# A change to a kernel

A Trainium2 kernel in raw Bass. Each change is traced through the code before it is run; then its result is given, and at the end why.

## The inputs

From the reference program:

~~~python
D_MODEL = 1024
BATCH = 1
SEQ = 512
DEPTH = 1
CHUNK = 64
N_MIXERS = 3
N_LAYERS_A = len(range(0, DEPTH, N_MIXERS))
N_LAYERS_B = len(range(1, DEPTH, N_MIXERS))
N_LAYERS_C = len(range(2, DEPTH, N_MIXERS))
RMS_EPS = 1e-6
D_FF = 4 * D_MODEL
CONV_W = 4
GDN_DK = 128
GDN_DV = 128
GDN_HEADS = D_MODEL // GDN_DK
GDN_QK = GDN_HEADS * GDN_DK
GDN_V = GDN_HEADS * GDN_DV
GDN_CONV_CH = 2 * GDN_QK + GDN_V
GDN_IN = GDN_CONV_CH + GDN_V + 2 * GDN_HEADS
S5_GROUP = 16
S5_GROUPS = D_MODEL // S5_GROUP
S5_STATE = 64
M2_INNER = 2 * D_MODEL
M2_HEAD_DIM = 64
M2_HEADS = M2_INNER // M2_HEAD_DIM
M2_GROUPS = 8
M2_HPG = M2_HEADS // M2_GROUPS
M2_STATE = 128
M2_BC = M2_GROUPS * M2_STATE
M2_CONV_CH = M2_INNER + 2 * M2_BC
M2_IN = M2_INNER + M2_CONV_CH + M2_HEADS
HEAD_DIM = 64
CONV_HEADS = 4
ATTN_HEADS = 8
SGU_HEADS = 4
CONV_W_2 = CONV_HEADS * HEAD_DIM
ATTN_W = ATTN_HEADS * HEAD_DIM
SGU_W = SGU_HEADS * HEAD_DIM
D_MIX = CONV_W_2 + ATTN_W + SGU_W
CONV_WIDTH = 3
def setup_inputs(seed=0):
    out = dict(first_inputs(seed))
    for name, value in second_inputs(seed + 1).items():
        if name != "x":
            out[name + "_2"] = value
    return out
def setup_inputs(seed=0):
    import zlib
    import numpy as np
    out = dict(_drawn_inputs(seed))
    spreads = {}
    factors = {'norm_mlp_g': 2.73,
     'gdn_o_norm_g': 3.709,
     'q_norm_g_2': 5.472,
     'k_norm_g_2': 7.43,
     'sgu_norm_g_2': 6.456,
     'sgu_b_2': 4.743,
     'norm3_g_2': 35.703}
    for name, (base, spread) in spreads.items():
        noise = np.random.default_rng([zlib.crc32(name.encode()), seed]).standard_normal(out[name].shape)
        drawn = base * np.exp(spread * noise) if base else spread * noise
        out[name] = __import__('jax').numpy.asarray(drawn.astype(out[name].dtype))
    for name, factor in factors.items():
        out[name] = (out[name] * factor).astype(out[name].dtype)
    return out
~~~

## The kernel

This version passes the check below. Parts that the changes do not touch are left out, as marked.

~~~python
from contextlib import ExitStack
import numpy as np
import concourse.bass as bass
from concourse import mybir
ACT = mybir.ActivationFunctionType
ALU = mybir.AluOpType
F32 = mybir.dt.float32
F32R = mybir.dt.float32r
BF16 = mybir.dt.bfloat16
P = 128
T = 512
D = 1024
KT = D // P
H = 8
C = T // P
EPS = 1e-6
LEVELS = 7
FF_GROUPS = 4
PAIRS = 4
TAPS = 4
HD = 64
TAPS2 = 3
LN_EXP = "natural_log_exp_and_others"
NEG = -1e30
U_OUT1 = 4 * H
U_FF1 = U_OUT1 + KT
U_PLE = U_FF1 + 16 * FF_GROUPS
U_ATT = U_PLE + 2
U_CONV = U_ATT + 4 * PAIRS
U_OUT2 = U_CONV + 6
U_FF2 = U_OUT2 + KT
U_GATE = U_FF2 + 16 * FF_GROUPS
U_END = U_GATE + KT
PC = {}
# ... lines 35 to 40 left out
NPAR = _n
ZAT = ((0, 0, 0), (1, 0, T), (2, 0, 2 * T), (1, 3 * P, T + 3 * P))
ZBANK = ((0, T), (T, T), (2 * T, 2 * P))
ZW = 2 * T + 2 * P
CST = 1280
class Unit:
    def __init__(self, const, reg=0, per=0):
        if isinstance(reg, int):
            const, reg, per = const + reg * per, 0, 0
        assert per % 4 == 0
        self.const, self.reg, self.per = const, reg, per
    def plus(self, n):
        return Unit(self.const + n, self.reg, self.per)
    def number(self, n=0):
        return self.const + n if self.per == 0 else self.reg * self.per + (self.const + n)
    def half(self, n=0):
        return self.const // 2 + n if self.per == 0 else self.reg * (self.per // 2) + (self.const // 2 + n)
    def known_below(self, n):
        return self.per == 0 and self.const < n
def build(nc, a, out):
    ctx = ExitStack()
    with ctx:
        def sb(name, shape, dt=F32):
            return ctx.enter_context(nc.sbuf_tensor(name, shape, dt))
        def bank(name):
            return ctx.enter_context(nc.psum_tensor(name, [P, T], F32))
        def sem(name):
            return ctx.enter_context(nc.semaphore(name))
# ... lines 69 to 80 left out
        def W(n, m=1):
            return work[:, n * T:(n + m) * T]
        def ch(ap, c):
            return ap[:, c * P:(c + 1) * P]
        def c3(ap):
            return ap.rearrange("p (c t) -> p c t", c=C)
        def ch5(ap, n):
            return ap[:, n * T:(n + 1) * T]
        def over_chunks(m):
            return m.unsqueeze(1).broadcast_to([P, C, P])
        def pc(name, n=0):
            lo = {"fn_g": NPAR, "q_g8": NPAR + KT}.get(name) or PC[name][0]
            return par[:, lo + n:lo + n + 1]
# ... lines 94 to 98 left out
        S = W(28)[:, 0:P]
# ... lines 100 to 107 left out
        proj = nc.dram_tensor("proj", (P, KT, T), F32, kind="Internal").ap()
        rows = nc.dram_tensor("rows", (2, C, H, P), F32, kind="Internal").ap()
        s_par, s_x, s_cst, s_wab = sem("params_in"), [sem(f"x_in{n}") for n in range(4)], sem("const_in"), sem("wab_in")
        w_in = [sem(f"weights_in{n}") for n in range(2)]
        hi_done, lo_done, unit_done = sem("hi_done"), sem("lo_done"), sem("unit_done")
        evac = [sem(f"acc_evacuated{n}") for n in range(2)]
        sqs, accs_t, rs_mm, lnd, rst = sem("squares"), sem("sq_sums"), sem("rstd_mm"), sem("ln_done"), sem("rstd_ready")
        hn_done, xh_done, xl_done = sem("hn_done"), sem("xh_done"), sem("xl_done")
        g_act, g_dve, g_pe, g_dma = sem("gate_act"), sem("gate_dve"), sem("gate_pe"), sem("gate_rows_out")
        rows_in, cur_done, conv_st = sem("rows_in"), sem("cur_done"), sem("conv_steps")
        silu_d, ksq_d, kss_mm, kln, krs, kqn = (sem("silu_done"), sem("kq_squared"), sem("kq_sums"), sem("kq_ln"),
# ... lines 119 to 170 left out
        def exists(u):
            return u.per != 0 or u.const < U_END
        def load_unit(sp, n, b):
            if not isinstance(n, int) or n >= 2:
                sp.wait_ge(lo_done, n - 1)
            sp.dma_start(raw[b][:].unsqueeze(1), a["weights"][:, bass.ds(n, 1), :]).then_inc(w_in[b], 16)
        def load_units(sp, first, last):
            with sp.Fori(first // 2, last // 2) as n:
                for b in range(2):
                    load_unit(sp, n * 2 + b, b)
        def split_hi(act, u):
            act.wait_ge(w_in[u.const % 2], u.half(1) * 16)
            if not u.known_below(4):
                act.wait_ge(unit_done, u.number(-3))
            nc.scalar.activation(wh[u.const % 4][:], raw[u.const % 2][:], ACT.Copy).then_inc(hi_done, 1)
        def split_lo(dve, u):
            dve.wait_ge(hi_done, u.number(1))
            if not u.known_below(4):
                dve.wait_ge(unit_done, u.number(-3))
            nc.vector.tensor_tensor(wl[u.const % 4][:], raw[u.const % 2][:], wh[u.const % 4][:].bitcast(F32),
                                    ALU.subtract).then_inc(lo_done, 1)
# ... lines 192 to 208 left out
        def run_unit(pe, u, mh, ml, gate=None, order=range(KT), freed=None):
            for _ in unit_steps(pe, u, mh, ml, gate, order, freed):
                pass
# ... lines 212 to 240 left out
        def pe_gate_steps(pe):
            def mm():
                pe.wait_ge(g_dve, 1)
                for k in range(KT):
                    hi, lo = wh[3][:, k * 16:(k + 1) * 16], wl[3][:, k * 16:(k + 1) * 16]
                    nc.tensor.matmul(ps[1][0:16, :], hi, yh[:, k, :], start=(k == 0), stop=False)
                    nc.tensor.matmul(ps[1][0:16, :], hi, yl[:, k, :], start=False, stop=False)
                    last = nc.tensor.matmul(ps[1][0:16, :], lo, yh[:, k, :], start=False, stop=(k == KT - 1))
                last.then_inc(g_pe, 1)
            def tr():
                pe.wait_ge(g_dve, 2)
                for c in range(C):
                    last = nc.tensor.transpose(ps[2][:, c * 16:(c + 1) * 16], ch(W(22), c)[0:16, :], ident[0:16, 0:16])
                last.then_inc(g_pe, 1)
            def cum():
                pe.wait_ge(g_dve, 5)
                nc.tensor.matmul(ps[3][:, 0:32], tri, small[:, 96:128], start=True, stop=True)
                nc.tensor.matmul(ps[3][:, 32:64], ones, small[:, 96:128], start=True, stop=True).then_inc(g_pe, 1)
            def row():
                pe.wait_ge(g_dve, 8)
                nc.tensor.transpose(ps[4][0:64, 0:P], tabs[:, 0:64], ident).then_inc(g_pe, 1)
            return [mm, tr, cum, row]
        def pe_head_steps(pe, i):
# ... lines 264 to 280 left out
            def level1():
                pe.wait_ge(m0_d, i)
                if not isinstance(i, int) or i > 1:
                    pe.wait_ge(oln, b)
                for c in range(C):
                    last = nc.tensor.transpose(ch(ps[4], c), ch(Mb[0], c), ident)
                last.then_inc(l1_d, 1)
            def x(n):
                def step():
                    pe.wait_ge(m_d, b * 6 + n)
                    pe.wait_ge(t_d, b * 6 + n)
                    for c in range(C):
                        last = nc.tensor.matmul(ch(ps[0], c), ch(Mb[n % 2], c), ch(Ti, c), start=True, stop=True)
                    last.then_inc(x_d, 1)
                return step
# ... lines 296 to 310 left out
            def w():
                pe.wait_ge(tt_d, i * LEVELS)
                for c in range(C):
                    last = nc.tensor.matmul(ch(ps[1], c), ch(kb, c), ch(TT, c), start=True, stop=True)
                last.then_inc(w_d, 1)
# ... lines 316 to 332 left out
            def os(c):
                def step():
                    pe.wait_ge(vn_d, b * 4 + c + 1)
                    if c < C - 1:
                        nc.tensor.matmul(ps[4][:, 0:P], ch(kd, c), ch(vn, c), start=True, stop=True).then_inc(su_d, 1)
                    if c == 0 and (not isinstance(i, int) or i > 1):
                        pe.wait_ge(o1_d, b)
                    last = nc.tensor.matmul(ch(ps[5], c), ch(vn, c), ch(qkd, c), start=(c == 0), stop=True)
                    if c == C - 1:
                        last.then_inc(o_d, 1)
                return step
            def norm():
                pe.wait_ge(osq_d, i)
                nc.tensor.matmul(ps[4][:], ones, osq, start=True, stop=True).then_inc(oss_d, 1)
            return ([first, level1] + [s for n in range(1, 7) for s in (x(n), tx(n))]
                    + [w] + [s for c in range(C) for s in (v(c), os(c))] + [norm])
        def pe_kq_norm(pe, i, n):
            if n == 0 and (not isinstance(i, int) or i > 0):
                pe.wait_ge(nw_d, i)
                pe.wait_ge(tt_d, i * LEVELS)
            pe.wait_ge(ksq_d, i * 2 + n + 1)
            nc.tensor.matmul(ps[1 + n][:], ones, (sk, sq)[n], start=True, stop=True).then_inc(kss_mm, 1)
        FILL = [4, 2, 2, 1, 2, 1, 2, 1, 2, 1, 2, 1, 2, 1, 0, 1, 1, 0, 1, 0, 1, 0, 2, 2]
        KQ_AT = {18: 0, 19: 1}
        assert sum(FILL) == 4 * KT
        LAST_FILL = [3, 2, 1, 0, 1, 0, 1, 0, 1, 0, 1, 0, 1, 1, 0, 0, 0, 0, 0, 0, 0, 0, 1, 1]
        assert sum(LAST_FILL) == 2 * (KT - 1)
        def pe_out_steps(pe):
# ... lines 361 to 374 left out
            yield
        def pe_gdn(pe, i, head, project, out_steps=None):
            def units():
                for n in range(4):
                    if not head:
                        yield from unit_steps(pe, Unit(n), yh, yl, x_gate if n == 0 else None)
                    else:
                        if n == 0 and isinstance(i, int):
                            pe.wait_ge(xl_done, KT)
                        yield from unit_steps(pe, Unit(n, i, 4), xh, xl)
            todo = units()
            def x_gate(k):
                pe.wait_ge(x_lo, k + 1)
            if head:
                for at, step in enumerate(pe_head_steps(pe, i)):
                    step()
# ... lines 391 to 421 left out
                    def gate(k):
                        pe.wait_ge(xl_done, x0 + k + 1)
# ... lines 424 to 431 left out
                    def gate(k):
                        pe.wait_ge(yl_done, hid_count(base, g) + k + 1)
                run_unit(pe, u, yh, yl, gate, freed=freed if n == KT - 1 else None)
        def hid_count(base, g):
            return (0 if base == U_FF1 else FF_GROUPS * KT) + g * KT
        def rstd_mm(pe, sums):
            pe.wait_ge(accs_t, sums)
            nc.tensor.matmul(ps[0][:], ones, accb, start=True, stop=True).then_inc(rs_mm, 1)
# ... lines 440 to 445 left out
            def vtok():
                u = Unit(U_ATT - 4 + 2, i, 4)
                pe.wait_ge(evac[u.const % 2], u.half(1))
                pe.wait_ge(qk_ln, i * 2)
                for c in range(C):
                    last = nc.tensor.transpose(ch(ps[4], c), ch(vr, c), ident)
                last.then_inc(vt_mm, 1)
            def scores(n):
                rows_ = slice(HD * n, HD * (n + 1))
                def step():
                    if n == 0:
                        pe.wait_ge(qk_n, i * 2)
                    if n > 0 or past:
                        pe.wait_ge(aw_d, b * 2 + n)
                    for kb, (z, at, _) in enumerate(ZAT):
                        nc.tensor.matmul(ps[z][:, at:at + T - kb * P], ch(kn, kb)[rows_, :], qn[rows_, kb * P:],
                                         start=(kb < 3), stop=False, skip_group_check=True)
                    for kb, (z, at, _) in enumerate(ZAT):
                        last = nc.tensor.matmul(ps[z][:, at:at + P], ident, negm, start=False, stop=False,
                                                skip_group_check=True)
                    last.then_inc(z_d, 1)
                return step
            def suffix(n):
                def step():
                    pe.wait_ge(sp_d, b * 2 + n + 1)
                    for kb, (z, at, _) in enumerate(ZAT):
                        for k2 in range(kb, C):
                            at2, w2 = ZAT[k2][2], T - k2 * P
                            last = nc.tensor.matmul(ps[z][:, at + (k2 - kb) * P:at + T - kb * P],
                                                    ntri if k2 == kb else nones, spz[:, at2:at2 + w2],
                                                    start=False, stop=(k2 == C - 1), skip_group_check=True)
                    last.then_inc(lw_d, 1)
                return step
            def attend(n):
                def step():
                    pe.wait_ge(aw_d, b * 2 + n + 1)
                    if n == 0:
                        pe.wait_ge(vt_d, i)
                        if past:
                            pe.wait_ge(al_d, b)
                    for kb, (_, _, at) in enumerate(ZAT):
                        last = nc.tensor.matmul(ps[3][HD * n:HD * (n + 1), kb * P:], ch(vt, kb)[:, HD * n:HD * (n + 1)],
                                                aw[:, at:at + T - kb * P], start=(kb == 0), stop=(kb == C - 1))
                    last.then_inc(av_d, 1)
                return step
            return [vtok, scores(0), suffix(0), attend(0), scores(1), suffix(1), attend(1)]
        def pe_qk_sum(pe, i, n):
            pe.wait_ge(qk_sq, i * 2 + n + 1)
            if not isinstance(i, int) or i > 0:
                pe.wait_ge(qk_ln, i * 2)
                pe.wait_ge(vt_d, i)
            nc.tensor.matmul(ps[5 - n][:], blk, (qs, ks)[n], start=True, stop=True).then_inc(qk_sum, 1)
# ... lines 498 to 511 left out
        ATT_FILL = [0, 8, 4, 0, 8, 4, 8]
        def pe_att(pe, i, head, project):
            normed = not (isinstance(i, int) and i == PAIRS)
            if not head:
                pe.wait_ge(s_cst, 32)
                def gate(k):
                    pe.wait_ge(xl_done, 2 * KT + k + 1)
# ... lines 519 to 531 left out
            def units():
                for n in range(4):
                    yield from unit_steps(pe, Unit(U_ATT + n, i, 4), xh, xl)
            todo, done = units(), 0
            for at, step in enumerate(pe_pair_steps(pe, i)):
                step()
                for _ in range(ATT_FILL[at]):
                    next(todo)
                    done += 1
                    if normed and done in (16, 24):
                        pe_qk_sum(pe, i, done // 8 - 2)
            for _ in todo:
# ... lines 544 to 569 left out
        def mixed_gate(k):
            if k < 2:
                nc.tensor.wait_ge(y_lo, (1, 4)[k])
            elif k == 2:
                nc.tensor.wait_ge(al_d, PAIRS)
            elif k >= 6:
                nc.tensor.wait_ge(y_lo, k - 4)
        def pe_final(pe):
            for n in range(KT):
                def gate(k):
                    pe.wait_ge(xl_done, 4 * KT + k + 1)
                run_unit(pe, Unit(U_GATE + n), xh, xl, gate if n == 0 else None)
                if n == 0:
                    rstd_mm(pe, 4 * KT)
# ... lines 584 to 618 left out
        def act_rstd(act, n, src, dst, scale, bias=0.0):
            act.wait_ge(rs_mm, n)
            nc.scalar.activation(dst, src, ACT.Ln, scale=scale, bias=EPS).then_inc(lnd, 1)
            act.wait_ge(lnd, n)
            nc.scalar.activation(dst, dst, ACT.Exp, scale=-0.5).then_inc(rst, 1)
        def act_silu(act, i, n, buf):
            nc.scalar.activation(buf, buf, ACT.Silu).then_inc(silu_d, 1)
        def act_gate_steps(act):
            def s1():
                act.wait_ge(g_dve, 4)
                nc.scalar.activation(small[:, 64:96], small[:, 0:32], ACT.Abs).then_inc(g_act, 1)
                act.wait_ge(g_act, 2)
                nc.scalar.activation(small[:, 64:96], small[:, 64:96], ACT.Exp, scale=-1.0).then_inc(g_act, 1)
                act.wait_ge(g_act, 3)
                nc.scalar.activation(small[:, 64:96], small[:, 64:96], ACT.Ln, bias=1.0).then_inc(g_act, 1)
                nc.scalar.activation(small[:, 128:160], small[:, 32:64], ACT.Exp, scale=-1.0).then_inc(g_act, 1)
                nc.scalar.activation(small[:, 160:168], par[:, PC["a_log"][0]:PC["a_log"][1]], ACT.Exp).then_inc(g_act, 1)
            def s2():
                act.wait_ge(g_dve, 8)
                nc.scalar.activation(tabs[:, 64:96], tabs[:, 0:32], ACT.Exp).then_inc(g_act, 1)
                nc.scalar.activation(tabs[:, 96:160], tabs[:, 96:160], ACT.Exp).then_inc(g_act, 1)
            def s3():
                act.wait_ge(g_dve, 10)
                act.dma_start(rows.rearrange("s c h t -> (s c h) t"), W(23)[0:64, 0:P]).then_inc(g_dma, 16)
            return s1, s2, s3
        def act_rows(act, i):
            for s, dst in ((0, grow), (1, brow)):
                src = rows[s][:, bass.ds(i, 1), :].rearrange("c a t -> (c a) t").partition_broadcast(P)
                act.dma_start(c3(dst), src).then_inc(rows_in, 16)
        def act_gdn(act, i, head, project):
            b = i - 1
            nonfirst = not isinstance(i, int) or i > 0
            def xcopy(n):
                act.wait_ge(x_d, b * 6 + n)
                if n > 1 or not isinstance(i, int) or i > 1:
                    act.wait_ge(xt_d, b * 6 + n - 1)
                nc.scalar.activation(Xs, ps[0][:], ACT.Copy).then_inc(xs_d, 1)
            def take(n, split=True):
                u = Unit(n, i, 4)
                if split:
                    split_hi(act, u.plus(2))
                act.wait_ge(unit_done, u.number(1))
                if n < 3:
                    if n > 0 or nonfirst:
                        act.wait_ge(conv_st, i * 12 + 4 * n)
                    else:
                        act.wait_ge(zp, 1)
                    nc.scalar.activation(xpad[:, 3:3 + T], acc[u.const % 2][:], ACT.Copy).then_inc(evac[u.const % 2], 1)
                else:
                    nc.scalar.activation(graw, acc[u.const % 2][:], ACT.Copy).then_inc(evac[u.const % 2], 1)
            def normed(first, last):
                for k in range(first, last):
                    act.wait_ge(xr_d, k + 1)
                    nc.scalar.activation(xh[:, k, :], W(11 + k), ACT.Copy, scale=pc("mix_g", k)).then_inc(xh_done, 1)
            if head:
                act.wait_ge(darg_d, i)
                nc.scalar.activation(dec, dec, ACT.Exp).then_inc(dec_d, 1)
                split_hi(act, Unit(1, i, 4))
                if not isinstance(i, int) or i > 1:
                    act.wait_ge(unit_done, Unit(-1, i, 4).number(1))
                    nc.scalar.activation(graw, acc[1][:], ACT.Copy).then_inc(evac[1], 1)
                if not isinstance(i, int) or i > 1:
                    act.wait_ge(qd_d, b)
                act.wait_ge(rows_in, i * 32)
                nc.scalar.activation(eg, grow, ACT.Exp).then_inc(eg_d, 1)
                xcopy(1)
                if project:
                    take(0)
                xcopy(2)
                xcopy(3)
                if project:
                    take(1)
                xcopy(4)
                xcopy(5)
                if project:
                    split_hi(act, Unit(4, i, 4))
                xcopy(6)
                if project:
                    take(2, split=False)
                    act.wait_ge(lt_d, i)
                    act.wait_ge(eg_d, i)
                    act_rows(act, i)
            else:
                s1, s2, s3 = act_gate_steps(act)
                split_hi(act, Unit(2))
                normed(0, 3)
                s1()
                split_hi(act, Unit(3))
                s2()
                split_hi(act, Unit(4))
                normed(3, KT)
                s3()
            if project:
                if head:
                    act_nw(act, i)
                    act_gs(act, i)
                act.wait_ge(conv_st, i * 12 + 4)
                nc.scalar.activation(kc, kc, ACT.Silu).then_inc(silu_d, 1)
                act.wait_ge(conv_st, i * 12 + 8)
                nc.scalar.activation(qc, qc, ACT.Silu).then_inc(silu_d, 1)
                act.wait_ge(silu_d, i * 4 + 2)
                nc.scalar.activation(sk, kc, ACT.Square).then_inc(ksq_d, 1)
                nc.scalar.activation(sq, qc, ACT.Square).then_inc(ksq_d, 1)
                act.wait_ge(conv_st, i * 12 + 12)
                nc.scalar.activation(vc, vc, ACT.Silu).then_inc(silu_d, 1)
            else:
                act_nw(act, i)
                act_gs(act, i)
            act.preload_act_table_set(LN_EXP)
            if project:
                for n, buf in enumerate((sk, sq)):
                    act.wait_ge(kss_mm, i * 2 + n + 1)
                    nc.scalar.activation(buf, ps[1 + n][:], ACT.Ln, bias=EPS).then_inc(kln, 1)
                for n, buf in enumerate((sk, sq)):
                    act.wait_ge(kln, i * 2 + n + 1)
                    nc.scalar.activation(buf, buf, ACT.Exp, scale=-0.5).then_inc(krs, 1)
                if not head:
                    act.wait_ge(g_dma, 16)
                    act_rows(act, i)
            if head:
                act.wait_ge(o_d, i)
                nc.scalar.activation(osq, ps[5][:], ACT.Square).then_inc(osq_d, 1)
                act.wait_ge(oss_d, i)
                nc.scalar.activation(osq, ps[4][:], ACT.Ln, scale=1.0 / P, bias=EPS).then_inc(oln, 1)
                act.wait_ge(oln, i)
                nc.scalar.activation(osq, osq, ACT.Exp, scale=-0.5).then_inc(ors, 1)
        def act_nw(act, i):
            act.wait_ge(w_d, i)
            nc.scalar.activation(nw, ps[1][:], ACT.Copy, scale=-1.0).then_inc(nw_d, 1)
        def act_gs(act, i):
            if not isinstance(i, int) or i > 1:
                act.wait_ge(yb_d, i - 1)
            act.wait_ge(evac[1], i * 2)
            nc.scalar.activation(gs, graw, ACT.Silu).then_inc(silu_d, 1)
        act_nrm = [KT]
        def act_norm_tile(act, m, b, half, gname):
            n = act_nrm[0]
            act_nrm[0] += 1
            act.wait_ge(evac[b], half)
            nc.scalar.activation(xh[:, m, :], h[:, m, :], ACT.Copy, scale=pc(gname, m)).then_inc(xh_done, 1)
            if n > KT:
                act.wait_ge(accs_t, n - KT)
            nc.scalar.activation(W(26), h[:, m, :], ACT.Square).then_inc(sqs, 1)
            if gname == "fn_g":
                if m > 0:
                    act.wait_ge(sums2, m)
                nc.scalar.activation(sq2, h[:, m, :], ACT.Square, scale=pc("fin_g", m)).then_inc(sqs2, 1)
        def act_mlp(act, base, g, first, last, gname):
            for n in range(KT):
                u = Unit(base + n, g, 16)
                split_hi(act, u.plus(2))
                if first and n == 0:
                    act_rstd(act, 2 if base == U_FF1 else 3, ps[0][:], rstd, 1.0 / D)
                cnt = hid_count(base, g) + n
                act.wait_ge(evac[u.const % 2], u.half(1))
                if not isinstance(cnt, int) or cnt > 0:
                    act.wait_ge(yl_done, cnt)
                nc.scalar.activation(hs, hr, ACT.Square).then_inc(hid_sq, 1)
                act.wait_ge(hid_sq, cnt + 1)
                nc.scalar.activation(yh[:, n, :], hs, ACT.Copy).then_inc(hid_h, 1)
            for n in range(KT):
                u = Unit(base + KT + n, g, 16)
                if exists(u.plus(2)):
                    split_hi(act, u.plus(2))
                if last and base == U_FF1 and n == KT - 1:
                    act.wait_ge(p_in, 16)
                    act.wait_ge(y_free, 1)
                    nc.scalar.activation(ph, praw, ACT.Copy).then_inc(p_hi, 1)
                if last:
                    act_norm_tile(act, n, u.const % 2, u.half(1), gname)
        hr, hs = W(24), W(25)
        def act_rsqrt(act, buf, src, scale, summed, summed_n, ln_sem, rs_sem, n):
            act.wait_ge(summed, summed_n)
            nc.scalar.activation(buf, src, ACT.Ln, scale=scale, bias=EPS).then_inc(ln_sem, 1)
            act.wait_ge(ln_sem, n)
            nc.scalar.activation(buf, buf, ACT.Exp, scale=-0.5).then_inc(rs_sem, 1)
        def act_proj(act, n):
            u = U_PLE + n
            split_hi(act, Unit(u + 2))
            if n == 1:
                act.wait_ge(p_lo, 1)
# ... lines 800 to 807 left out
            act.dma_start(proj[:, 4 * n:4 * n + 4, :], stage[n].rearrange("p (k t) -> p k t", t=T)).then_inc(pp_out[n], 16)
        def act_att(act, i, head, project):
            b = i - 1
            past = not isinstance(i, int) or i > 1
            normed = not (isinstance(i, int) and i == PAIRS)
            def hi(n):
                split_hi(act, Unit(U_ATT + n + 2, i, 4))
            def soft(n):
                act.wait_ge(z_d, b * 2 + n + 1)
                if n > 0 or past:
                    act.wait_ge(sp_d, b * 2 + n)
                for z, (at, w) in enumerate(ZBANK):
                    last = nc.scalar.activation(az[:, at:at + w], ps[z][:, 0:w], ACT.Abs)
                last.then_inc(abs_d, 1)
                act.wait_ge(abs_d, b * 2 + n + 1)
                nc.scalar.activation(az, az, ACT.Exp, scale=-1.0).then_inc(ez_d, 1)
                act.wait_ge(ez_d, b * 2 + n + 1)
                nc.scalar.activation(az, az, ACT.Ln, bias=1.0).then_inc(lz_d, 1)
            def weights(n):
                act.wait_ge(lw_d, b * 2 + n + 1)
                if n > 0 or past:
                    act.wait_ge(av_d, b * 2 + n)
                for z, (at, w) in enumerate(ZBANK):
                    last = nc.scalar.activation(aw[:, at:at + w], ps[z][:, 0:w], ACT.Exp)
                last.then_inc(aw_d, 1)
            def square(n):
                u = Unit(U_ATT + n, i, 4)
                act.wait_ge(evac[u.const % 2], u.half(1))
                if head:
                    act.wait_ge(qk_n, i * 2)
                nc.scalar.activation((qs, ks)[n], (qr, kr)[n], ACT.Square).then_inc(qk_sq, 1)
            def rsqrt(n):
                act_rsqrt(act, (qs, ks)[n], ps[5 - n][:], 1.0 / HD, qk_sum, i * 2 + n + 1, qk_ln, qk_rs, i * 2 + n + 1)
            if not head:
                act_proj(act, 0)
                act_rsqrt(act, rf, ps[0][:], 1.0 / D, rs2_mm, 1, ln2, rs2, 1)
# ... lines 844 to 862 left out
            weights(0)
            if normed:
                square(0)
            soft(1)
            if normed:
                square(1)
                rsqrt(0)
            hi(2)
            weights(1)
            if normed:
                rsqrt(1)
            hi(3)
        def act_conv_sgu(act):
# ... lines 876 to 879 left out
            for t in range(2):
                act.wait_ge(gelu_d, 3 + t)
                nc.scalar.activation((qs, ks)[t], ch5(uv, 2 + t), ACT.Square).then_inc(sg_sq, 1)
            split_hi(act, Unit(U_CONV + 6))
            act.preload_act_table_set(LN_EXP)
            for t in range(2):
# ... lines 886 to 889 left out
            nc.scalar.activation(vtok[0], ps[0][:], ACT.Copy).then_inc(sg_cp[0], 1)
            split_hi(act, Unit(U_CONV + 7))
            for t in range(2):
                act.wait_ge(sg_y, t + 1)
# ... lines 894 to 896 left out
        def act_final(act):
            act_rstd(act, 4, ps[0][:], rstd, 1.0 / D)
            for n in range(KT):
                u = Unit(U_GATE + n)
                if exists(u.plus(2)):
                    split_hi(act, u.plus(2))
                act.wait_ge(evac[u.const % 2], u.half(1))
                nc.scalar.activation(gz[n % 2], gz[n % 2], ACT.Sigmoid).then_inc(gate_s, 1)
        @block.scalar
        def _(act):
            act.preload_act_table_set(LN_EXP)
            act.wait_ge(s_par, 16)
            for k in range(KT):
# ... lines 910 to 912 left out
                if k == 1:
                    split_hi(act, Unit(0))
                nc.scalar.activation(W(11 + k), h[:, k, :], ACT.Square).then_inc(sqs, 1)
            act.wait_ge(s_wab, 16)
            nc.scalar.activation(wh[3][:, 0:P], W(21)[:, 0:P], ACT.Copy).then_inc(g_act, 1)
            split_hi(act, Unit(1))
            act_rstd(act, 1, ps[0][:], W(20), 1.0 / D)
            act_gdn(act, 0, False, True)
# ... lines 921 to 924 left out
            for n in range(KT):
                u = Unit(U_OUT1 + n)
                split_hi(act, u.plus(2))
                act_norm_tile(act, n, u.const % 2, u.half(1), "mlp_g")
            act_mlp(act, U_FF1, 0, True, False, None)
# ... lines 930 to 938 left out
            for n in range(KT):
                u = Unit(U_OUT2 + n)
                split_hi(act, u.plus(2))
                act_norm_tile(act, n, u.const % 2, u.half(1), "n2_g")
            act_mlp(act, U_FF2, 0, True, False, None)
# ... lines 944 to 953 left out
            def masks(i):
                b = i - 1
                pool.wait_ge(lt_d, i)
                for n in range(1, LEVELS):
                    if n == 1 and (not isinstance(i, int) or i > 1):
                        pool.wait_ge(x_d, b * 6)
                    if n == 2:
                        pool.wait_ge(tt_d, b * LEVELS + 1)
                        pool.wait_ge(l1_d, i)
                    if n > 2:
                        pool.wait_ge(x_d, b * 6 + n - 2)
                    nc.gpsimd.tensor_tensor(c3(Mb[n % 2]), c3(Lt), over_chunks(ch(cst, n)), ALU.mult).then_inc(m_d, 1)
# ... lines 966 to 968 left out
        def dve_gate_steps(dve):
            ab = small[:, 0:64].rearrange("p (x c h) -> p c x h", x=2, c=C)
            def s1():
                dve.wait_ge(g_pe, 1)
                nc.vector.tensor_tensor(W(22)[0:16, :], ps[1][0:16, :], W(20)[0:16, :], ALU.mult).then_inc(g_dve, 1)
            def s2():
                dve.wait_ge(g_pe, 2)
                src = ps[2][:, 0:64].rearrange("p (c x h) -> p x c h", x=2, c=C)
                dtb = par[:, PC["dt_b"][0]:PC["dt_b"][1]].unsqueeze(1).broadcast_to([P, C, H])
                nc.vector.tensor_tensor(small[:, 0:32].rearrange("p (c h) -> p c h", c=C), src[:, 0], dtb,
                                        ALU.add).then_inc(g_dve, 1)
                nc.vector.tensor_copy(small[:, 32:64].rearrange("p (c h) -> p c h", c=C), src[:, 1]).then_inc(g_dve, 1)
                dve.wait_ge(g_act, 6)
                nc.vector.scalar_tensor_tensor(out=small[:, 64:96], in0=small[:, 0:32], scalar=0.0, in1=small[:, 64:96],
                                               op0=ALU.max, op1=ALU.add).then_inc(g_sp, 1)
                dve.wait_ge(g_sp, 1)
                ea = small[:, 160:168].unsqueeze(1).broadcast_to([P, C, H])
                nc.vector.scalar_tensor_tensor(out=small[:, 96:128].rearrange("p (c h) -> p c h", c=C),
                                               in0=small[:, 64:96].rearrange("p (c h) -> p c h", c=C), scalar=-1.0, in1=ea,
                                               op0=ALU.mult, op1=ALU.mult).then_inc(g_dve, 1)
                nc.vector.tensor_scalar(small[:, 128:160], small[:, 128:160], 1.0, None, ALU.add).then_inc(g_sp, 1)
                dve.wait_ge(g_sp, 2)
                nc.vector.reciprocal(tabs[:, 32:64], small[:, 128:160]).then_inc(g_dve, 1)
                dve.wait_ge(g_pe, 3)
                nc.vector.tensor_copy(tabs[:, 0:32], ps[3][:, 0:32]).then_inc(g_dve, 1)
                nc.vector.tensor_copy(tabs[:, 128:160], ps[3][:, 32:64]).then_inc(g_sp, 1)
                dve.wait_ge(g_sp, 3)
                dve.wait_ge(g_dve, 7)
                nc.vector.tensor_tensor(tabs[:, 96:128], tabs[:, 128:160], tabs[:, 0:32], ALU.subtract).then_inc(g_dve, 1)
            def s3():
                dve.wait_ge(g_act, 8)
                nc.vector.tensor_tensor(tabs[:, 64:96], tabs[:, 64:96], tabs[:, 32:64], ALU.mult).then_inc(g_dve, 1)
                dve.wait_ge(g_pe, 4)
                dve.wait_ge(g_dve, 9)
                nc.vector.tensor_copy(W(23)[0:64, 0:P], ps[4][0:64, 0:P]).then_inc(g_dve, 1)
            return s1, s2, s3
        g_sp = sem("gate_dve_inner")
        def tc(table, c):
            return tcur[:, table * C + c:table * C + c + 1]
        def dve_gdn(dve, i, head, project):
            b = i - 1
            def cur():
                if head:
                    nc.vector.tensor_copy(tcur.unsqueeze(2), tab5[:, :, bass.ds(b, 1)]).then_inc(cur_done, 1)
                if project:
                    nc.vector.tensor_copy(cwc.unsqueeze(2), cwall[:, :, bass.ds(i, 1)]).then_inc(cur_done, 1)
# ... lines 1015 to 1021 left out
                def tap(j):
                    return cwc[:, sec * TAPS + j:sec * TAPS + j + 1]
# ... lines 1024 to 1030 left out
            def conv(n):
                for _ in conv_steps(n):
                    pass
            def upd(n):
                dve.wait_ge(xt_d, b * 6 + n) if n == 6 else dve.wait_ge(tx_d, b * 5 + n)
                if n < 6:
                    nc.vector.tensor_tensor(Ti, ps[1][:], Ti, ALU.add).then_inc(t_d, 1)
                    dve.wait_ge(xt_d, b * 6 + n)
                nc.vector.tensor_tensor(TT, ps[2][:], TT, ALU.add).then_inc(tt_d, 1)
            def take(n):
                split_lo(dve, Unit(n + 2))
                dve.wait_ge(unit_done, n + 1)
                if n > 0:
                    dve.wait_ge(conv_st, 4 * n)
                nc.vector.tensor_tensor(xpad[:, 3:3 + T], acc[n % 2][:], W(20), ALU.mult).then_inc(evac[n % 2], 1)
                conv(n)
            def normed(first, last):
                for k in range(first, last):
                    dve.wait_ge(xh_done, k + 1)
                    nc.vector.scalar_tensor_tensor(out=xl[:, k, :], in0=W(11 + k), scalar=pc("mix_g", k),
                                                   in1=xh[:, k, :].bitcast(F32), op0=ALU.mult, op1=ALU.subtract).then_inc(xl_done, 1)
            cur()
            if head:
                dve.wait_ge(cur_done, i * 2)
                dve.wait_ge(rows_in, i * 32)
                for c in range(C):
                    ins = nc.vector.tensor_scalar(ch(dec, c), ch(grow, c), tc(0, c), 0.0, ALU.subtract, ALU.min)
                ins.then_inc(darg_d, 1)
                dve.wait_ge(dec_d, i)
                nc.vector.tensor_tensor(c3(dec), c3(dec), over_chunks(tri), ALU.mult).then_inc(dm_d, 1)
                dve.wait_ge(dm_d, i)
                nc.vector.tensor_tensor(Lt, dec, brow, ALU.mult).then_inc(lt1_d, 1)
                dve.wait_ge(lt1_d, i)
                dve.wait_ge(kk_d, i)
                nc.vector.tensor_tensor(Lt, ps[0][:], Lt, ALU.mult).then_inc(lt_d, 1)
                dve.wait_ge(lt_d, i)
                nc.vector.tensor_tensor(c3(Mb[0]), c3(Lt), over_chunks(ch(cst, 0)), ALU.mult).then_inc(m0_d, 1)
                dve.wait_ge(qk_d, i)
                nc.vector.tensor_tensor(qkd, ps[1][:], dec, ALU.mult).then_inc(qkd_d, 1)
                dve.wait_ge(m0_d, i)
                nc.vector.tensor_tensor(c3(TT), c3(Mb[0]), over_chunks(ident), ALU.add).then_inc(tt_d, 1)
                split_lo(dve, Unit(1, i, 4))
                dve.wait_ge(l1_d, i)
                nc.vector.tensor_tensor(c3(Ti), c3(ps[4][:]), over_chunks(ident), ALU.add).then_inc(t_d, 1)
                dve.wait_ge(ktr_d, i)
                for c in range(C):
                    nc.vector.tensor_scalar(ch(kb, c), ch(ps[2], c), tc(2, c), None, ALU.mult)
                    ins = nc.vector.tensor_scalar(ch(kd, c), ch(ps[2], c), tc(3, c), None, ALU.mult)
                ins.then_inc(ktok_d, 1)
                if project:
                    split_lo(dve, Unit(2, i, 4))
                upd(1)
                dve.wait_ge(vtr_d, i)
                for c in range(C):
                    ins = nc.vector.tensor_scalar(ch(vb, c), ch(ps[3], c), tc(1, c), None, ALU.mult)
                ins.then_inc(vb_d, 1)
                upd(2)
                if project:
                    conv(0)
                upd(3)
                if not isinstance(i, int) or i > 1:
                    dve_output(dve, b)
                upd(4)
                if project:
                    split_lo(dve, Unit(3, i, 4))
                dve.wait_ge(eg_d, i)
                nc.vector.tensor_tensor(qd, qT, eg, ALU.mult).then_inc(qd_d, 1)
                upd(5)
                if project:
                    conv(1)
                upd(6)
                v_taps = conv_steps(2)
                for c in range(C):
                    dve.wait_ge(v_d, b * 4 + c + 1)
                    nc.vector.tensor_copy(ch(vn, c), ch(ps[3], c)).then_inc(vn_d, 1)
                    if c < C - 1:
                        dve.wait_ge(su_d, b * 3 + c + 1)
                        if c == 0:
                            nc.vector.tensor_copy(S, ps[4][:, 0:P]).then_inc(s_d, 1)
                        else:
                            dve.wait_ge(s_d, b * 3 + c)
                            nc.vector.scalar_tensor_tensor(out=S, in0=S, scalar=tc(4, c), in1=ps[4][:, 0:P],
                                                           op0=ALU.mult, op1=ALU.add).then_inc(s_d, 1)
                    if project and c < 2:
                        next(v_taps)
                        next(v_taps)
                if project:
                    split_lo(dve, Unit(4, i, 4))
            else:
                s1, s2, s3 = dve_gate_steps(dve)
                take(0)
                s1()
                s2()
                normed(0, 3)
                take(1)
                s3()
                normed(3, 5)
                take(2)
                normed(5, KT)
                dve.wait_ge(unit_done, 4)
                nc.vector.tensor_tensor(graw, acc[1][:], W(20), ALU.mult).then_inc(evac[1], 1)
            if project:
                for n, (dst, src, rs) in enumerate(((kT, kc, sk), (qT, qc, sq))):
                    dve.wait_ge(krs, i * 2 + n + 1)
                    sc = (1.0, float(P) ** -0.5)[n]
                    nc.vector.scalar_tensor_tensor(out=dst, in0=src, scalar=sc, in1=rs, op0=ALU.mult, op1=ALU.mult)\
                      .then_inc(kqn, 1)
        def dve_output(dve, i):
            b = i - 1
            if True:
                dve.wait_ge(ors, i)
                nc.vector.tensor_tensor(yb, ps[5][:], osq, ALU.mult).then_inc(o1_d, 1)
                dve.wait_ge(o1_d, i)
                dve.wait_ge(silu_d, i * 4)
                nc.vector.scalar_tensor_tensor(out=yb, in0=yb, scalar=pc("onorm_g"), in1=gs, op0=ALU.mult,
                                               op1=ALU.mult).then_inc(yb_d, 1)
                dve.wait_ge(yb_d, i)
                nc.vector.tensor_scalar(yh[:, bass.ds(b, 1), :], yb.unsqueeze(1), 1.0, None, ALU.mult).then_inc(yh_d, 1)
                dve.wait_ge(yh_d, i)
                nc.vector.tensor_tensor(yl[:, bass.ds(b, 1), :], yb.unsqueeze(1),
                                        yh[:, bass.ds(b, 1), :].bitcast(F32), ALU.subtract).then_inc(yl_d, 1)
        tile_n = [KT]
        def dve_stream_tile(dve, m, u, gname):
            b = u.const % 2
            dve.wait_ge(unit_done, u.number(1))
            nc.vector.tensor_tensor(h[:, m, :], acc[b][:], h[:, m, :], ALU.add).then_inc(evac[b], 1)
            if gname is None:
                return
            n = tile_n[0]
            tile_n[0] += 1
            dve.wait_ge(xh_done, n + 1)
            nc.vector.scalar_tensor_tensor(out=xl[:, m, :], in0=h[:, m, :], scalar=pc(gname, m),
                                           in1=xh[:, m, :].bitcast(F32), op0=ALU.mult, op1=ALU.subtract).then_inc(xl_done, 1)
            dve.wait_ge(sqs, n + 1)
            if m == 0:
                ins = nc.vector.tensor_copy(accb, W(26))
            else:
                dve.wait_ge(accs_t, n - KT)
                ins = nc.vector.tensor_tensor(accb, accb, W(26), ALU.add)
            ins.then_inc(accs_t, 1)
            if gname == "fn_g":
                dve.wait_ge(sqs2, m + 1)
                if m == 0:
                    ins = nc.vector.tensor_copy(sum2, sq2)
                else:
                    dve.wait_ge(sums2, m)
                    ins = nc.vector.tensor_tensor(sum2, sum2, sq2, ALU.add)
                ins.then_inc(sums2, 1)
        def dve_mlp(dve, base, g, first, last, gname):
            for n in range(KT):
                u = Unit(base + n, g, 16)
                b = u.const % 2
                split_lo(dve, u.plus(2))
                cnt = hid_count(base, g) + n
                dve.wait_ge(unit_done, u.number(1))
                if first and n == 0:
                    dve.wait_ge(rst, 2 if base == U_FF1 else 3)
                if not isinstance(cnt, int) or cnt > 0:
                    dve.wait_ge(hid_sq, cnt)
                nc.vector.scalar_tensor_tensor(out=hr, in0=acc[b][:], scalar=0.0, in1=rstd, op0=ALU.max,
                                               op1=ALU.mult).then_inc(evac[b], 1)
                dve.wait_ge(hid_h, cnt + 1)
                nc.vector.tensor_tensor(yl[:, n, :], hs, yh[:, n, :].bitcast(F32), ALU.subtract).then_inc(yl_done, 1)
            for n in range(KT):
                u = Unit(base + KT + n, g, 16)
                if exists(u.plus(2)):
                    split_lo(dve, u.plus(2))
                if last and base == U_FF1 and n == KT - 1:
                    dve.wait_ge(p_hi, 1)
                    nc.vector.tensor_tensor(pl, praw, ph.bitcast(F32), ALU.subtract).then_inc(p_lo, 1)
                dve_stream_tile(dve, n, u, gname if last else None)
        def dve_take(dve, i, n, dst):
            u = Unit(U_ATT + n, i, 4)
            dve.wait_ge(unit_done, u.number(1))
            nc.vector.tensor_tensor(dst, acc[u.const % 2][:], tscale, ALU.mult).then_inc(evac[u.const % 2], 1)
        def dve_att(dve, i, head, project):
            b = i - 1
            past = not isinstance(i, int) or i > 1
            normed = not (isinstance(i, int) and i == PAIRS)
            def lo(n):
                split_lo(dve, Unit(U_ATT + n + 2, i, 4))
            def softplus(n):
                dve.wait_ge(lz_d, b * 2 + n + 1)
                if n > 0 or past:
                    dve.wait_ge(lw_d, b * 2 + n)
                for z, (at, w) in enumerate(ZBANK):
                    last = nc.vector.scalar_tensor_tensor(out=spz[:, at:at + w], in0=ps[z][:, 0:w], scalar=0.0,
                                                          in1=az[:, at:at + w], op0=ALU.max, op1=ALU.add)
                last.then_inc(sp_d, 1)
            def normal(n):
                dve.wait_ge(qk_rs, i * 2 + n + 1)
                if head:
                    dve.wait_ge(z_d, i * 2)
                nc.vector.scalar_tensor_tensor(out=(qn, kn)[n], in0=(qr, kr)[n], scalar=pc(("q_g8", "k_g")[n]),
                                               in1=(qs, ks)[n], op0=ALU.mult, op1=ALU.mult).then_inc(qk_n, 1)
            def gating():
                u = Unit(U_ATT + 3, i, 4)
                dve.wait_ge(unit_done, u.number(1))
                if isinstance(i, int):
                    nc.vector.tensor_tensor(ch5(uv, i), acc[u.const % 2][:], tscale, ALU.mult).then_inc(evac[u.const % 2], 1)
                else:
                    dst = uv.rearrange("p (j t) -> p j t", t=T)[:, bass.ds(i, 1), :]
                    nc.vector.tensor_tensor(dst, acc[u.const % 2][:].unsqueeze(1), tscale.unsqueeze(1), ALU.mult)\
                      .then_inc(evac[u.const % 2], 1)
            if not head:
                split_lo(dve, Unit(U_PLE + 2))
                split_lo(dve, Unit(U_PLE + 3))
# ... lines 1238 to 1261 left out
            softplus(0)
            dve_take(dve, i, 0, qr if normed else conv_in[0])
            lo(1)
            dve_take(dve, i, 1, kr if normed else conv_in[1])
            softplus(1)
            lo(2)
            if normed:
                normal(0)
                dve.wait_ge(vt_mm, i)
            dve_take(dve, i, 2, vr if normed else conv_in[2])
            if not normed:
                dve_conv(dve, 0)
            lo(3)
            if normed:
                normal(1)
                gating()
# ... lines 1278 to 1301 left out
            def y_low(n, k, src):
                dve.wait_ge(y_hi, n + 1)
                nc.vector.tensor_tensor(yl[:, k, :], src, yh[:, k, :].bitcast(F32), ALU.subtract).then_inc(y_lo, 1)
            def gate(t):
                dve.wait_ge(sg_mm, t + 1)
                bias = bsT[:, t * P:(t + 1) * P].unsqueeze(1).broadcast_to([P, C, P])
                nc.vector.tensor_tensor(c3(sgy[t]), c3(ps[2 + t][:]), bias, ALU.add).then_inc(sg_b, 1)
                dve.wait_ge(sg_b, t + 1)
                nc.vector.tensor_tensor(sgy[t], sgy[t], ch5(uv, t), ALU.mult).then_inc(sg_y, 1)
# ... lines 1311 to 1330 left out
            def finish(n):
                dve.wait_ge(gate_s, n + 1)
                nc.vector.tensor_tensor(gz[n % 2], gz[n % 2], ch5(pp, n), ALU.mult).then_inc(gate_p, 1)
                dve.wait_ge(gate_p, n + 1)
                nc.vector.tensor_tensor(h[:, n, :], h[:, n, :], gz[n % 2], ALU.add).then_inc(h_final, 1)
# ... lines 1336 to 1394 left out
def constants():
    j, i = np.mgrid[0:P, 0:P]
    keep = np.concatenate([j == i, j >= 0, j <= i], axis=1).astype(np.float32)
    levels = []
    for n in range(LEVELS):
        s = 1 << n
        levels.append((j // (2 * s) == i // (2 * s)) & (j // s % 2 == 0) & (i // s % 2 == 1))
    levels = np.where(np.concatenate(levels, axis=1), np.float32(-1), np.float32(0))
    second = np.concatenate([np.where(j >= i, -1.0, 0.0), np.full((P, P), -1.0), np.where(i <= j, NEG, 0.0),
                             np.where(j // HD == i // HD, 1.0, 0.0)], axis=1).astype(np.float32)
    return keep, levels, second
def pack(weights):
    def unit(w, col, row=0):
        return w[row:row + D, col:col + P].reshape(KT, P, P).transpose(1, 0, 2).reshape(P, D)
# ... lines 1409 to 1425 left out
def kernel(**x):
    import concourse.bacc as bacc
    from concourse.bass_utils import run_bass_kernel_spmd
    return launch(x, bacc, run_bass_kernel_spmd)
def launch(x, bacc, run):
    def tiles(v):
        return np.asarray(v).reshape(-1, P).T
# ... lines 1433 to 1435 left out
    params = np.concatenate([
        tiles(x["norm_mix_g"][0]), tiles(x["norm_mlp_g"][0]), tiles(x["final_norm_g"]), tiles(x["norm1_g_2"][0]),
        tiles(x["norm2_g_2"][0]), tiles(x["norm3_g_2"][0]), cw, cw2, tiles(x["gdn_o_norm_g"][0]),
        tiles(np.tile(x["q_norm_g_2"][0], 2)), tiles(np.tile(x["k_norm_g_2"][0], 2)), tiles(x["sgu_norm_g_2"][0]),
# ... lines 1440 to 1453 left out
    a = {k: nc.dram_tensor("in_" + k, v.shape, mybir.dt.from_np(v.dtype), kind="ExternalInput").ap() for k, v in arrays.items()}
    out = nc.dram_tensor("outT", (D, T), F32, kind="ExternalOutput").ap()
# ... lines 1456 to 1459 left out
~~~

## The check

Each version is built for the chip and then run in the instruction-level simulator with its race detector on. The run must end, and the outputs must be finite and agree with the reference within bounds. A version can fail by a data race, a semaphore race, a deadlock, NaN or inf, wrong values, a read of memory that it has not written, or a refusal by the build. The simulator fills memory that was never written with NaN and refuses most reads of bytes that still belong to an earlier tile. The race detector takes semaphore waits and drains, with what follows from them, as order. Queue order serves between TensorE's matmuls and transposes, except in the row-tile case below; on another engine it does not order a compute instruction's write after an earlier compute instruction's read, whatever the distance. It also counts as data races, when nothing orders them, two engines on one PSUM bank and 32-partition quadrant, reads included; two matmuls from different row tiles of one tiling mode into one bank and quadrant; and two Pool instructions in which different Q7 cores both read or both write the same 16 partitions, the cores being counted from each operand's start partition. A wait on an engine's compute instruction covers its earlier compute instructions. Most reads of SBUF or PSUM bytes last written under another tensor's name are refused, padding included.

## Change 1, to the kernel above

~~~diff
--- before.py
+++ after.py
@@ -701,13 +701,12 @@
             else:
                 s1, s2, s3 = act_gate_steps(act)
                 split_hi(act, Unit(2))
+                split_hi(act, Unit(3))
                 normed(0, 3)
                 s1()
-                split_hi(act, Unit(3))
+                split_hi(act, Unit(4))
                 s2()
-                split_hi(act, Unit(4))
                 normed(3, KT)
-                s3()
             if project:
                 if head:
                     act_nw(act, i)
@@ -719,6 +718,8 @@
                 act.wait_ge(silu_d, i * 4 + 2)
                 nc.scalar.activation(sk, kc, ACT.Square).then_inc(ksq_d, 1)
                 nc.scalar.activation(sq, qc, ACT.Square).then_inc(ksq_d, 1)
+                if not head:
+                    s3()
                 act.wait_ge(conv_st, i * 12 + 12)
                 nc.scalar.activation(vc, vc, ACT.Silu).then_inc(silu_d, 1)
             else:
@@ -1120,13 +1121,12 @@
                 s1, s2, s3 = dve_gate_steps(dve)
                 take(0)
                 s1()
+                take(1)
                 s2()
                 normed(0, 3)
-                take(1)
+                take(2)
                 s3()
-                normed(3, 5)
-                take(2)
-                normed(5, KT)
+                normed(3, KT)
                 dve.wait_ge(unit_done, 4)
                 nc.vector.tensor_tensor(graw, acc[1][:], W(20), ALU.mult).then_inc(evac[1], 1)
             if project:
~~~

### Trace

1. The diff, in order.
- ACT, non-head branch: `split_hi(act, Unit(3))` moves from after `s1()` to directly behind `split_hi(act, Unit(2))`. `split_hi(act, Unit(4))` moves ahead of `s2()`. `s3()` leaves this branch. Touched: `wh[3]`, `wh[0]`, `raw[1]`, `raw[0]`, `hi_done`.
- ACT, project part: for a non-head trip `s3()` runs after the two Square instructions. Touched: `W(23)`, `rows`, `g_dma`.
- DVE: `take(1)` now precedes `s2()`, `take(2)` precedes `s3()`, and `normed(3, KT)` is in one piece after `s3()`. Touched: `wl[3]`, `wl[0]`, `xpad`, `acc`, `conv_st`, `g_dve`, `g_pe`, `xl`.

2. Can DVE `take(1)` get its hi part? It runs `split_lo(dve, Unit(3))`, which waits `hi_done >= 4`. ACT now issues units 0, 1, 2, 3 before `s1`, and `s1` is what blocks on `g_dve >= 4`. Left at its old place, the split would have closed a cycle; in its new place 4 is reached before that block.

3. `take(2)` needs `hi_done >= 5`, from `split_hi(act, Unit(4))`, which follows ACT `s1`. That needs `g_dve` 4, from DVE `s2`, which precedes `take(2)`. Unit 4 waits `unit_done >= 1` and `w_in[0] >= 48`. Its load waits `lo_done >= 3`, given by `take(0)`. No cycle arises here.

4. Counts of `g_dve`: the first comes before this branch, DVE `s1` gives 2, `s2` gives 3 to 8, `s3` gives 9 and 10. DVE `s2` waits `g_act >= 6`: 1 before, then five in ACT `s1`. DVE `s3` waits `g_act >= 8`, from ACT `s2`. ACT `s3` waits `g_dve >= 10`, and its Silus need `conv_st` 4 and 8, already given by `take(0)` and `take(1)`. `act_rows` still waits `g_dma >= 16`. These agree.

5. PE places unit 1 and `cum` in lines 391 to 421, which are left out. `take(1)` waits `unit_done >= 2` before `s2` can raise `g_dve` to 5 for `cum`. Whether unit 1 precedes `cum` there cannot be read.

6. What lies in `wh[3]` when unit 3 is split? ACT wrote it earlier with `nc.scalar.activation(wh[3][:, 0:P], W(21)[:, 0:P], ACT.Copy).then_inc(g_act, 1)`. PE `mm` reads `wh[3][:, k * 16:(k + 1) * 16]` for k = 0 to 7, columns 0 to 127, the gate weights. `split_hi` of unit 3 writes all of `wh[3]`, those columns included.

7. Which wait keeps the write behind the read? For u = 3, `known_below(4)` is true, so the `unit_done` wait is skipped. The only wait is `w_in[1] >= 32`, since `half(1)` is 2. That load waits `lo_done >= 2`, the low split of unit 1, which by its wait needs only the high split. In the old order ACT `s1` waited `g_dve >= 4`; DVE reaches 4 only after `g_pe` 1 and 2, and `g_pe` 1 is `mm` complete. That wait held the write, and the split now sits ahead of it.

8. Could another earlier ACT wait cover `mm`? `act_rstd(act, 1, ...)` waits `rs_mm >= 1`, a PE increment covering earlier PE instructions. It would serve only if `mm` were issued before the matmul that raises `rs_mm` to 1. The PE placement is left out. In `pe_final` the statistic matmul follows the first unit directly, but this is no evidence for `mm`. No printed line gives that order, and no printed ACT wait ahead of the split names `g_pe` 1 or a later `g_dve`.

9. The low half: DVE writes `wl[3]` in `take(1)`, after DVE `s1` waited `g_pe >= 1`. `mm` has finished reading `wl[3]` by then, so this half is closed.

10. `xpad` and `acc` in the moved takes: `take(1)` waits `conv_st >= 4`, `take(2)` waits 8, and each waits its `unit_done`. The slots of `kc`, `qc`, `vc`, `sk`, `sq` are left out, so overlap with `W(11 + k)`, `W(22)` or `W(23)` cannot be judged.

11. Weighing: the early overwrite of `wh[3]` is the first fault met. ACT writes what PE `mm` reads, with the guarding wait now behind the write. On an unlucky timing the gate projections would use unit 3's weights, but the race detector would report the unordered pair first. The doubt is the unseen PE order against `rs_mm`; a hang through `cum` is the second possibility. The forecast is a data race.

Verdict before the run: it fails with a data race (chance of passing: 23 in 100).

### Result

The version failed with a data race.

~~~text
RaceCondition: Single-core race (core 0)
WRITE(wh3) without proper synchronization with prior op READ(wh3) which is PE instruction #34, but this WRITE is only synchronized with PE instructions through #32.
Prior Instruction I-243 :  PE Matmult out=[dt.float32@ps1_set:[[512, 16], [1, 512]]] in=[dt.float32r@yl_set:[[4096, 128], [1, 512]], dt.float32r@wh3_set:[[1024, 128], [1, 16]]] start_tensor_calc=False stop_tensor_calc=False tile_size=(128, 32) tile_position=(0, 0) 
Current Instruction I-4886 : ACT Activation wait:S[weights_in1]>=32 out=[dt.float32r@wh3_set:[[1024, 128], [1, 1024]]] in=[dt.float32@raw1_set:[[1024, 128], [1, 1024]], 0, 1, 0] func=ActivationFunctionType.Copy  update:S[hi_done]++1
~~~

## Trying a fix

Step 7 found this fault. The prior READ(wh3), PE instruction #34, is a matmul of `mm`; ACT's `split_hi(act, Unit(3))` carries only `weights_in1` >= 32 and is ordered through PE #32. It needs `g_pe` 1 first; moving it back behind `s1()` would close step 2's cycle.

~~~diff
--- before.py
+++ after.py
@@ -702,4 +702,5 @@
                 s1, s2, s3 = act_gate_steps(act)
                 split_hi(act, Unit(2))
+                act.wait_ge(g_pe, 1)
                 split_hi(act, Unit(3))
                 normed(0, 3)
~~~

`g_pe` reaches 1 when the last matmul of `mm` completes, so the write of `wh[3]` follows all its reads. `mm` needs `g_dve` 1 and, in the passing order, ran without unit 3's split, so the wait itself closes no cycle. The remaining risk is left out of print: `take(1)` needs unit 1 before `cum`, `take(2)` needs unit 2, and the earlier convolutions may reuse live slots. That keeps the chance moderate. Chance of passing: 66 in 100.

The patched version passed the check.

The run confirms that a wait for `g_pe` 1 closes the reported pair, and that neither a hang through `cum` nor a clash of slots shows in the simulator; the patched version was not run on a chip. The patch cures the fault and keeps every move of change 1. It rules out any overlap of `mm` with ACT's unit 3 split and with `normed(0, 3)`, which stands behind the wait though its copies do not write `wh[3]`.

## Why change 1 failed

The rule comes from the check's description: queue order on ACT does not help here, and a write after another engine's read needs semaphore order that covers that read. Before the change `act.wait_ge(g_dve, 4)` in `s1` gave it, since DVE reaches 4 only behind its waits on PE.

The result on a chip could be wrong too: the Trainium skill's overview says engines run in parallel and unsynchronised access to the same memory is a real hazard.

The trace in hindsight. The forecast was right. Step 7 decided it, with the right buffer, engines and wait value; step 6 supplied the columns. Recounted: ACT's `g_act` reaches 6 after `s1` and 8 after `s2`; DVE's `g_dve` reaches 8 after `s2` and 10 after `s3`; unit 4 needs 48 on `w_in[0]`. Step 8 left open whether an ACT wait such as `rs_mm` covers `mm`; the message settles that ACT's cover stops short of the read. Step 5 rested on left-out PE lines and step 10 on left-out buffer slots. The patched version keeps those moves and passes, so neither a hang nor an overlap shows in the simulator.

To carry over. When a load or split into a reused buffer moves ahead of a step on its own engine, check whether a wait inside that step was what ordered the write behind another engine's last read, above all where the first units skip the buffer's usual reuse wait.
